# A change to a kernel

A Trainium2 kernel in raw Bass. Each change is traced through the code before it is run; then its result is given, and at the end why.

## The inputs

From the reference program:

~~~python
D_MODEL = 1024
BATCH = 1
SEQ = 512
DEPTH = 1
D_MIX = 2 * D_MODEL
SSD_INNER = D_MIX // 2
SSD_HEAD_DIM = 64
SSD_HEADS = SSD_INNER // SSD_HEAD_DIM
SSD_GROUPS = 2
SSD_HEADS_PER_GROUP = SSD_HEADS // SSD_GROUPS
SSD_STATE = 128
CONV_WIDTH = 4
CONV_DIM = SSD_INNER + 2 * SSD_GROUPS * SSD_STATE
CHUNK = 128
POOL_WINDOWS = (2, 4, 8, 16)
POOL_WIDTH = D_MIX - SSD_INNER
POOL_GROUP_DIM = POOL_WIDTH // len(POOL_WINDOWS)
IN_PROJ_DIM = SSD_INNER + CONV_DIM + SSD_HEADS + POOL_WIDTH
MEM_LEN = 256
XATTN_HEADS = 4
XATTN_HEAD_DIM = D_MODEL // XATTN_HEADS
D_FF = int(math.ceil((8 * D_MODEL / 3) / 256) * 256)
EPS = 1e-6
DEPTH_2 = 2
N_A_LAYERS = DEPTH_2 // 2
N_B_LAYERS = DEPTH_2 - N_A_LAYERS
HEAD_DIM = 64
SB_HEADS = D_MODEL // HEAD_DIM
NSA_HEADS = D_MODEL // HEAD_DIM
NSA_KV_GROUPS = 4
NSA_HPG = NSA_HEADS // NSA_KV_GROUPS
CMP_LEN = 32
CMP_STRIDE = 16
CMP_HIDDEN = 256
SEL_LEN = 64
SEL_TOPK = 16
WINDOW = 512
D_FF_2 = 4 * D_MODEL
ROPE_THETA = 500000.0
def setup_inputs(seed=0):
    out = dict(first_inputs(seed))
    for name, value in second_inputs(seed + 1).items():
        if name != "x":
            out[name + "_2"] = value
    return out
def setup_inputs(seed=0):
    import zlib
    import numpy as np
    out = dict(_drawn_inputs(seed))
    spreads = {}
    factors = {'conv_b': 2.851,
     'd_skip': 6.62,
     'ssd_norm': 4.462,
     'pool_scale': 4.826,
     'xattn_norm': 8.0,
     'mem_norm': 8.0,
     'ffn_norm': 4.197,
     'kv_norm_2': 8.0,
     'cmp_pos_2': 2.78,
     'nsa_gate_b_2': 7.194,
     'final_norm_2': 2.87}
    for name, (base, spread) in spreads.items():
        noise = np.random.default_rng([zlib.crc32(name.encode()), seed]).standard_normal(out[name].shape)
        drawn = base * np.exp(spread * noise) if base else spread * noise
        out[name] = __import__('jax').numpy.asarray(drawn.astype(out[name].dtype))
    for name, factor in factors.items():
        out[name] = (out[name] * factor).astype(out[name].dtype)
    return out
~~~

## The kernel

This version passes the check below. Parts that the changes do not touch are left out, as marked.

~~~python
import concourse.bass as bass
from concourse import mybir
import numpy as np
F = mybir.dt.float32
I32 = mybir.dt.int32
R = mybir.dt.float32r
BF = mybir.dt.bfloat16
ALU = mybir.AluOpType
ACT = mybir.ActivationFunctionType
AX = mybir.AxisListType
S, D, ML = 512, 1024, 256
NEG = -1.0e30
COLS = {}
# ... lines 14 to 32 left out
        at, w = CONST[name]
# ... lines 34 to 46 left out
        at = CONST["CNT"][0] + 16 * n
# ... lines 48 to 51 left out
        at = CONST["NEGM"][0] + 32 * b
# ... lines 53 to 69 left out
class Mark:
    def __init__(self, lane, sem, by=1):
        self.lane, self.sem, self.by, self.n, self.values, self.final = lane, sem, by, 0, {}, False
    def up(self, *key):
        self.n += self.by
        self.lane.last = (self.sem, self.n)
        if key:
            assert not self.final or self.values[key] == self.n, (self.sem.name, key)
            assert self.final or key not in self.values, (self.sem.name, key)
            self.values[key] = self.n
        return self.sem, self.by
    def name(self, *key):
        self.values[key] = self.n
    def at(self, *key):
        if not self.final:
            return self.sem, self.by
        return self.sem, self.values[key]
    def now(self):
        return self.sem, self.n
class Skipped:
    def then_inc(self, sem, by):
        return None
class Engine:
# ... lines 93 to 96 left out
    def wait_ge(self, sem, value):
        if self.seen.get(sem.name, 0) < value:
            self.seen[sem.name] = value
            if self.e is not None:
                self.e.wait_ge(sem, value)
# ... lines 102 to 121 left out
        self.copy = e.copy if e else self.skip
        self.dma_start = e.dma_start if e else self.skip
        self.preload_act_table_set = e.preload_act_table_set if e else self.skip
# ... lines 125 to 139 left out
    def next(self):
        b = self.bufs[self.i % len(self.bufs)]
        self.i += 1
        return b
class Pair:
    def __init__(self, hi, lo):
        self.hi, self.lo = hi, lo
def program(nc, A, cols_d, const_d, out_d):
    NR, NH = 5, 4
# ... lines 149 to 155 left out
    def sb(name, shape, dt=F):
        t = nc.alloc_sbuf_tensor_at(name, shape, dt, offset=base[0])
        base[0] += size(shape, dt)
        assert base[0] <= limit, (name, base[0], limit)
        return t
# ... lines 161 to 163 left out
        def sb(self, name, shape, dt=F):
            t = nc.alloc_sbuf_tensor_at(f"{self.tag}_{name}", shape, dt, offset=self.at)
            self.at += size(shape, dt)
            assert self.at <= limit, (name, self.at, limit)
            return t
    cols = sb("cols", [128, NCOLS])
    cst = sb("cst", [128, CONST["TRI"][0]])
    maskb = sb("maskb", [128, 4, 128], BF)
# ... lines 172 to 174 left out
    H = sb("H", [128, 8, S])
    RAW = [sb(f"raw{i}", [128, 1024]) for i in range(NR)]
    WH = [sb(f"wh{i}", [128, 1024], R) for i in range(NH)]
    WL = [sb(f"wl{i}", [128, 1024], R) for i in range(NH)]
    XAT = base[0]
    X = Pair(sb("XH", [128, 8, S], R), sb("XL", [128, 8, S], R))
# ... lines 181 to 184 left out
    tmp = Ring([Buf(sb(f"tmp{i}", [128, S])) for i in range(4)])
# ... lines 186 to 189 left out
    PS = [Buf(nc.alloc_psum_tensor(f"ps{i}", [128, 512], F)) for i in range(8)]
    psr = Ring(PS[0:7])
    NB = PS[7]
# ... lines 193 to 197 left out
    w_in = [mark(s_, f"weights_in_{i}", 16) for i in range(NR)]
    x_in = [mark(s_, f"x_in_{n}", 16) for n in range(4)]
# ... lines 200 to 203 left out
    w_hi, w_lo = mark(a_, "weights_hi"), mark(v_, "weights_lo")
    x_hi, x_lo = mark(a_, "x_hi"), mark(v_, "x_lo")
    h_new, v_made = mark(v_, "h_new"), mark(v_, "dve_made")
    a_made, g_made = mark(a_, "act_made"), mark(g_, "pool_made")
    act_squared = mark(a_, "act_squared")
    proj, turned = mark(pe_, "projected"), mark(pe_, "turned")
    summed, scored, mixed = mark(pe_, "summed"), mark(pe_, "scored"), mark(pe_, "mixed")
    def col(name, k, n=1, p=128):
        at, _ = COLS[name]
        return cols[0:p, at + k:at + k + n]
    def con(name, p0=0, p1=128, a=0, b=None):
        at, w = CONST[name]
        return cst[p0:p1, at + a:at + (w if b is None else b)]
    use = {}
    def plan(buf, ev, *freed):
        assert ev not in use, ev
        use[ev] = (buf.t, buf.freed)
        buf.freed = list(freed)
    def take(e, ev):
        t, freed = use[ev]
        for m, key in freed:
            e.wait_ge(*m.at(*key))
        return t
    def got(ev):
        return use[ev][0]
    def fence(e, stage):
        for lane in (pe_, v_, a_, g_):
            if lane.ends.get(stage) is not None:
                e.wait_ge(*lane.ends[stage])
    RW, RI, U, UI, plain_units = [], {}, [], {}, set()
    raw_done = {}
    def raw(name, ap):
        RI[name] = len(RW)
        RW.append(ap)
        return RI[name]
    def operand(name, kind, r, shape):
        UI[name] = len(U)
        U.append((kind, r, shape))
        return UI[name]
    def unit(name, ap, plain=False):
        r = raw(name, ap)
        q = operand(name, "unit", r, ap.shape[1:])
# ... lines 246 to 251 stand in the diff
        before = pairs_of.get("last")
        q0 = operand(name + ":22", "odd", b, [4, 128])
        q1 = operand(name + ":1", "unit", a, [8, 128])
        operand(name + ":12", "sum", (name, 0), [8, 128])
        operand(name + ":43", "sum", (name, 1), [8, 128])
        raw_done[b] = [(w_lo, (q0,)), (g_made, ("wsum", name, 1))]
        raw_done[a] = [(w_lo, (q1,)), (g_made, ("wsum", name, 1))]
        pairs_of[name] = (a, b, q0, before)
        pairs_of["last"] = name
    def wcols(w, c0, n=128, r0=0, r1=None):
# ... lines 262 to 269 stand in the diff
    def unit_out_pool(half):
        for o in range(4):
            unit(f"op{half}{o}", wcols(w_out, 256 * o, 256, 1024 + 512 * half, 1536 + 512 * half))
    for k in range(8, 12):
        unit(f"xbc{k}", wcols(w_in_, 1024 + 128 * k))
# ... lines 275 to 279 left out
    for k in range(8):
        unit(f"xbc{k}", wcols(w_in_, 1024 + 128 * k))
# ... lines 282 to 316 left out
        for kind, g, c in ffn_jobs(gated, groups):
# ... lines 318 to 347 left out
        kind, o = r // 2 % 2, r % 2
# ... lines 349 to 363 left out
    def shaped(t, i):
        k, n = U[i][2]
        return t[:, 0:k * n].rearrange("p (k n) -> p k n", k=k)
    def raw_tile(r):
        ap = RW[r]
        k, n = ap.shape[1:]
        return RAW[r % NR][:, 0:k * n].rearrange("p (k n) -> p k n", k=k)
    def wait_source(e, i):
        kind, r, _ = U[i]
        if kind == "sum":
            e.wait_ge(*g_made.at("wsum", *r))
        else:
            e.wait_ge(*w_in[r % NR].at(r))
    def source(i):
        kind, r, _ = U[i]
# ... lines 379 to 381 left out
    def sp_weight(e, r):
        if r >= NR:
            for m, key in raw_done[r - NR]:
                e.wait_ge(*m.at(*key))
        e.dma_start(raw_tile(r), RW[r]).then_inc(*w_in[r % NR].up(r))
    nexts = {}
    def act_weights(e, upto):
        for i in range(nexts["hi"], min(upto + 1, len(U))):
            nexts["hi"] = i + 1
            if i in plain_units:
                continue
            wait_source(e, i)
            if i >= NH:
                e.wait_ge(*proj.at("unit", i - NH))
            e.copy(shaped(WH[i % NH], i), source(i)).then_inc(*w_hi.up(i))
    def dve_weights(e, upto):
        for i in range(nexts["lo"], min(upto + 1, len(U))):
            nexts["lo"] = i + 1
            if i in plain_units:
                continue
            wait_source(e, i)
            e.wait_ge(*w_hi.at(i))
            e.tensor_tensor(shaped(WL[i % NH], i), source(i), shaped(WH[i % NH], i).bitcast(F),
                            ALU.subtract).then_inc(*w_lo.up(i))
    def pool_sums(e, name, turned):
        a, b, q0, before = pairs_of[name]
        ta, tb = raw_tile(a), raw_tile(b)
        e.wait_ge(*w_in[b % NR].at(b))
        if turned:
            e.wait_ge(*x_lo.at("t" + turned, 0))
        elif before:
            e.wait_ge(*w_lo.at(UI[before + ":12"]))
        e.tensor_tensor(SU[0][:, 0:4, :], tb[:, 0::2, :], tb[:, 1::2, :], ALU.add).then_inc(*g_made.up())
        e.wait_ge(*g_made.now())
        e.wait_ge(*w_in[a % NR].at(a))
        e.tensor_tensor(SU[0][:, 4:8, :], SU[0][:, 0:4, :], ta[:, 0::2, :], ALU.subtract).then_inc(
            *g_made.up("wsum", name, 0))
        if turned:
            e.wait_ge(*x_lo.at("t" + turned, 1))
        elif before:
            e.wait_ge(*w_lo.at(UI[before + ":43"]))
# ... lines 423 to 426 left out
    def mm(e, out, a, b, start, stop):
        return e.matmul(out, a, b, start=start, stop=stop, skip_group_check=True)
    def project(e, name, x, tag, out, key, nk=8, c=0, k0=0, n=S, m=128):
        i = UI[name]
        e.wait_ge(*w_lo.at(i))
        wh, wl = shaped(WH[i % NH], i), shaped(WL[i % NH], i)
# ... lines 433 to 441 left out
    def act_hi(e, x, tag, k, src, scale=None, n=S):
        if scale is None:
            e.copy(x.hi[:, k, 0:n], src).then_inc(*x_hi.up(tag, k))
        else:
            e.activation(x.hi[:, k, 0:n], src, ACT.Copy, scale=scale).then_inc(*x_hi.up(tag, k))
    def dve_lo(e, x, tag, k, src, scale=None, n=S):
        hi, lo = x.hi[:, k, 0:n], x.lo[:, k, 0:n]
        e.wait_ge(*x_hi.at(tag, k))
        if scale is None:
            e.tensor_tensor(lo, src, hi.bitcast(F), ALU.subtract).then_inc(*x_lo.up(tag, k))
        else:
            e.scalar_tensor_tensor(lo, src, scale, hi.bitcast(F), ALU.mult, ALU.subtract).then_inc(*x_lo.up(tag, k))
    def turns(e, out, blocks):
        for o, p, src, ident in blocks:
            f = e.transpose(out[0:p, o:o + src.shape[0]], src, ident)
        return f
# ... lines 458 to 485 left out
    def act_square(e, n, k, src):
        e.activation(square_of(e, n, k)[:, :], src, ACT.Square).then_inc(*act_squared.up(n, k))
    def pool_add(e, n, k, squared):
        if k and not lone(n, k):
# ... lines 490 to 494 left out
            e.tensor_tensor(a[:, :], a[:, :], got(("sq", n, k))[:, :], ALU.add).then_inc(*g_made.up("acc", n, k))
# ... lines 496 to 519 left out
    def dve_diag(e, n):
        d = take(e, ("diag", n))
        e.wait_ge(*v_made.at("inv", n))
        e.tensor_tensor(d[:, :].rearrange("p (i c) -> p i c", i=4), con("I").unsqueeze(1).to_broadcast([128, 4, 128]),
                        inv(n).unsqueeze(2).to_broadcast([128, 4, 128]), ALU.mult).then_inc(*v_made.up("diag", n))
# ... lines 525 to 530 left out
    def act_rs(e, n, readers):
        e.wait_ge(*mixed.at("spread", n))
        for m, key in readers:
            e.wait_ge(*m.at(*key))
        e.copy(rs[:, :], got(("spread", n))[:, :]).then_inc(*a_made.up("rs", n))
    def scaled(e, n, dst, bank, p=128):
        e.wait_ge(*a_made.at("rs", n))
        return e.tensor_tensor(dst, bank[0:p, :], rs[0:p, :], ALU.mult)
    def add_h(e, ver, was, o, src):
        e.wait_ge(*h_new.at(was, o))
        e.tensor_tensor(H[:, o, :], H[:, o, :], src, ALU.add).then_inc(*h_new.up(ver, o))
    xt = Phase(PH0, "p0").sb("xt", [128, 4, D])
# ... lines 543 to 547 left out
    def mask_of(name):
        at = CONST[name][0] - CONST["TRI"][0]
        return masks[:, at:at + 128]
    def h_x(k):
# ... lines 552 to 571 stand in the diff
                e.wait_ge(*a_made.at("xsq", i - 1))
            e.activation(xscr[:, :], xt[:, i, :], ACT.Square, accum_out=xsum[:, i:i + 1]).then_inc(*a_made.up("xsq", i))
    def sp_start(e, n):
        e.dma_start(xt[:, :, 256 * n:256 * n + 256], xv[:, :, 256 * n:256 * n + 256]).then_inc(*x_in[n].up(0))
# ... lines 576 to 602 stand in the diff
        e.wait_ge(*cst_in.at(0))
        e.tensor_copy(Ib[:, :], con("I"))
        for n, name in enumerate(("NEGT", "NEGC", "NEGS", "NEGM")):
            e.tensor_copy(maskb[:, n, :], mask_of(name))
# ... lines 607 to 610 left out
    ph = Phase(PH0, "mx")
# ... lines 612 to 623 left out
    pads = Ring([Buf(ph.sb(f"pad{i}", [128, 528])) for i in range(2)])
    dtt = ph.sb("dtt", [128, 10, 64])
    early = Phase(PH0 + 4 * 8 * S * 4, "mv")
    pads5 = Ring(pads.bufs + [Buf(early.sb(f"p{i}", [128, 528])) for i in range(3)])
    sums = Ring([Buf(early.sb(f"s{i}", [128, 528])) for i in range(4)])
# ... lines 629 to 635 stand in the diff
    JM += [("pool", g, m) for g in (2, 3) for m in range(2)]
    JM += [("xbc", 0), ("xbc", 1)]
    JM += [("op", 1, o, m) for o in range(4) for m in range(2)]
    JM += [("xbc", k) for k in range(2, 8)]
    JM += [("z", k) for k in range(8)]
    NM = len(JM) - 5
    LAG = 4
    NZ = {k: NM - 3 + k for k in range(8)}
    NOP = {half: max(n for n, j in enumerate(JM) if j[:2] == ("op", half)) for half in range(2)}
    NPOOL = max(n for n, j in enumerate(JM) if j[0] == "pool")
    def mix_unit(n):
        kind, *a = JM[n]
        return kind + "".join(str(i) for i in (a[:2] if kind == "op" else a[:1]))
    def plan_mix_evict(n):
        kind, *a = JM[n]
# ... lines 651 to 661 left out
    def plan_mix_late(n):
        kind, *a = JM[n]
        if kind == "dt":
            plan(NB, ("dtT",), (v_made, ("dt4",)))
        elif kind == "v":
            plan(tmp.next(), ("vo", n), (x_lo, ("dp", a[0])))
        elif kind == "xbc":
            k = a[0]
            freed = (v_made, ("xc", k)) if k < 8 else (v_made, ("btok", k - 8)) if k < 10 else (a_made, ("cb", k - 10))
            plan(psr.next(), ("turn", n), freed)
    def mix_bank_freed(n):
        kind, *a = JM[n]
        if kind == "pool":
            return x_lo, (f"yp{a[0] // 2}", 2 * (a[0] % 2) + a[1])
        if kind == "op":
            return h_new, (f"p{a[0]}", 2 * a[1] + a[2])
# ... lines 678 to 690 stand in the diff
            for b in late_at(n):
                plan_mix_late(b)
            if n == 23:
                plan(NB, ("dtsum",), (a_made, ("ed",)), (v_made, ("adiff",)))
            if n == 29:
                plan(NB, ("cpT",), (a_made, ("cp",)))
# ... lines 697 to 699 left out
        for cg in NCG[0:3]:
            plan(tmp.next(), ("xd", *cg), (mixed, ("state", *cg)))
        plan(psr.next(), ("mix", NM), mix_bank_freed(NM))
        for n, cg in enumerate(NCG):
            plan(psr.next(), ("state", *cg), (v_made, ("prev", *cg)))
# ... lines 705 to 732 left out
        tmp.i = 0
        plan_mix_out()
    def pe_mix_job(e, n):
        kind, *a = JM[n]
        t = take(e, ("mix", n))
        name, key = mix_unit(n), ("mix", n)
        if kind == "pool":
            g, m = a
            project(e, name, dp, "dp", t[:, :], key, nk=2, c=128 * m, k0=2 * g)
# ... lines 742 to 756 stand in the diff
            t = take(e, ("turn", n))
            e.wait_ge(*a_made.at("conv", k))
            if k >= 10:
# ... lines 760 to 764 left out
            else:
                src = bc[:, k - 8, :] if k >= 8 else xsf[:, k, :]
                f = turns(e, t, [(128 * c, 128, src[:, 128 * c:128 * c + 128], con("I")) for c in range(4)])
                f.then_inc(*turned.up("xbc", k))
# ... lines 769 to 772 left out
    def pe_head_a(e, h):
        t = take(e, ("hs", h))
        e.wait_ge(*a_made.at("cp"))
        mm(e, t[:, :], sel[:, 0, h:h + 1].to_broadcast([48, 128]), cp[:, :], True, False).then_inc(*scored.up("a", h))
# ... lines 777 to 784 left out
    def pe_head_b(e, h):
# ... lines 786 to 794 left out
            f = mm(e, out, xc[:, c, 64 * h:64 * h + 64], sg[:, 128 * c:128 * c + 128], c == 0, c == 0)
            if c:
                f = mm(e, out, prev[:, c - 1, 64 * h:64 * h + 64], eb[:, 128 * c:128 * c + 128], False, True)
# ... lines 798 to 805 stand in the diff
                pe_mix_late(e, b)
            if n == 23:
                t = take(e, ("dtsum",))
                e.wait_ge(*v_made.at("dt"))
                mm(e, t[:, 0:64], con("TU"), tcol(1), True, True).then_inc(*scored.up("acs"))
            if n == 25:
                t = got(("dtsum",))
                e.wait_ge(*v_made.at("acs"))
                mm(e, t[:, 64:128], con("LAST"), tcol(2), True, True).then_inc(*scored.up("last"))
            if n == 29:
# ... lines 816 to 819 left out
                f.then_inc(*turned.up("cp"))
# ... lines 821 to 847 left out
    def act_mix_late(e, n):
# ... lines 849 to 853 left out
        elif kind == "xbc" and a[0] >= 10:
            g = a[0] - 10
            e.wait_ge(*scored.at("cb", g))
            e.copy(cb[:, g, :], got(("turn", n))[:, :]).then_inc(*a_made.up("cb", g))
    def act_mix_tap(e, n):
        kind, *a = JM[n]
        if kind == "xbc":
            k = a[0]
            if k == 0:
                e.wait_ge(*proj.at("mix", NPOOL))
            o, t = take(e, ("co", n)), got(("pad", n))
            e.wait_ge(*v_made.at("scaled", n))
            e.activation(o[:, :], t[:, 13:525], ACT.Copy, scale=col("conv_w", k)).then_inc(*a_made.up("tap", k))
    def act_mix_evict(e, n):
# ... lines 868 to 874 left out
        elif kind == "pool":
            k = 2 * a[0] + a[1]
            e.wait_ge(*proj.at("mix", n))
            if k >= 4:
                e.wait_ge(*proj.at("mix", NOP[0]))
            act_hi(e, yp, f"yp{k // 4}", k % 4, got(("mix", n))[:, :], col("pool_scale", k))
        elif kind == "z":
            e.wait_ge(*v_made.at("scaled", n))
# ... lines 883 to 886 left out
    def act_mix(e):
        for n in range(NM):
            act_weights(e, UI[mix_unit(n)] + 2)
            for b in evicted_at(n):
                if n > 2:
                    act_mix_tap(e, b)
            if n == 0:
                e.wait_ge(*v_made.at("eps"))
# ... lines 895 to 901 stand in the diff
            for b in late_at(n):
                act_mix_late(e, b)
            if n == 18:
# ... lines 905 to 910 left out
            if n == 30:
                e.wait_ge(*turned.at("cp"))
                e.copy(cp[:, :], got(("cpT",))[0:48, :]).then_inc(*a_made.up("cp"))
        act_mix_evict(e, NM - 1)
        act_weights(e, UI[mix_unit(NM)] + 2)
# ... lines 916 to 920 left out
        for h in range(19):
# ... lines 922 to 932 left out
            if h == 16:
                for k in (6, 7):
                    e.wait_ge(*v_made.at("scaled", NZ[k]))
# ... lines 936 to 941 left out
    def act_y(e, j):
        e.wait_ge(*v_made.at("y", j))
        if j == 0:
            e.wait_ge(*proj.at("mix", NZ[7]))
        act_hi(e, X, "y", j, xsf[:, j, :], col("ssd_norm", j))
        act_square(e, "y", j, xsf[:, j, :])
    def dve_mix_evict(e, n):
        kind, *a = JM[n]
        if kind == "pool":
            return
        bank = got(("mix", n))
# ... lines 953 to 959 stand in the diff
        elif kind == "op":
            half, o, m = a
            o = 2 * o + m
            if half == 0:
                e.wait_ge(*h_x(o)[0].at(*h_x(o)[1]))
                e.tensor_tensor(H[:, o, :], H[:, o, :], bank[:, :], ALU.add).then_inc(*h_new.up("p0", o))
            else:
                add_h(e, "p1", "p0", o, bank[:, :])
        elif a[0] < 6:
            t = take(e, ("zt", n))
            scaled(e, "n1", t[:, :], bank).then_inc(*v_made.up("scaled", n))
        else:
            e.wait_ge(*g_made.at("vsum", 7))
            e.wait_ge(*v_made.at("pooled", 7))
            e.wait_ge(*v_made.at("conv", 11))
            e.wait_ge(*a_made.at("conv", 11))
            scaled(e, "n1", zt[:, a[0], :], bank).then_inc(*v_made.up("scaled", n))
    def dve_mix_conv(e, n):
        kind, *a = JM[n]
        if kind == "xbc":
            k = a[0]
            t, o = got(("pad", n)), got(("co", n))
            e.wait_ge(*v_made.at("scaled", n))
            e.wait_ge(*a_made.at("tap", k))
            for j in range(1, 4):
                f = e.scalar_tensor_tensor(o[:, :], t[:, 13 + j:525 + j], col("conv_w", 12 * j + k), o[:, :],
                                           ALU.mult, ALU.add)
                if j < 3:
                    f.then_inc(*v_made.up())
                    e.wait_ge(*v_made.now())
            f.then_inc(*v_made.up("conv", k))
        elif kind == "pool":
            k = 2 * a[0] + a[1]
            e.wait_ge(*proj.at("mix", n))
            dve_lo(e, yp, f"yp{k // 4}", k % 4, got(("mix", n))[:, :], col("pool_scale", k))
    def dve_step(e, part):
        if part == 0:
            e.wait_ge(*turned.at("dt"))
            bias = col("dt_bias", 0, 16).unsqueeze(1).to_broadcast([128, 4, 16])
            e.tensor_tensor(tv(4), got(("dtT",))[:, 0:64].rearrange("p (c h) -> p c h", c=4), bias,
                            ALU.add).then_inc(*v_made.up("dt4"))
        elif part == 1:
            e.wait_ge(*v_made.at("dt4"))
            e.wait_ge(*a_made.at("eabs"))
            e.tensor_scalar(tcol(6), tcol(5), 2.0, None, ALU.add).then_inc(*v_made.up())
            e.wait_ge(*v_made.now())
            e.reciprocal(tcol(6), tcol(6)).then_inc(*v_made.up())
            e.wait_ge(*v_made.now())
            e.tensor_tensor(tcol(5), tcol(5), tcol(6), ALU.mult).then_inc(*v_made.up())
            e.wait_ge(*v_made.now())
            e.tensor_tensor(tcol(6), tcol(5), tcol(5), ALU.mult).then_inc(*v_made.up())
            e.wait_ge(*v_made.now())
            e.tensor_scalar(tcol(7), tcol(6), 2.0 / 15, 2.0 / 13, ALU.mult, ALU.add).then_inc(*v_made.up("poly"))
        else:
            e.wait_ge(*v_made.at("poly"))
            for m in (11, 9, 7) if part == 2 else (5, 3, 1):
                e.tensor_tensor(tcol(7), tcol(7), tcol(6), ALU.mult).then_inc(*v_made.up())
                e.wait_ge(*v_made.now())
                e.tensor_scalar(tcol(7), tcol(7), 2.0 / m, None, ALU.add).then_inc(*v_made.up())
                e.wait_ge(*v_made.now())
            if part == 3:
                e.tensor_tensor(tcol(7), tcol(7), tcol(5), ALU.mult).then_inc(*v_made.up())
                e.wait_ge(*v_made.now())
                e.scalar_tensor_tensor(tcol(0), tcol(4), 0.0, tcol(7), ALU.max, ALU.add).then_inc(*v_made.up())
                e.wait_ge(*v_made.now())
# ... lines 1025 to 1027 left out
    def dve_mix_late(e, n):
        kind, *a = JM[n]
        if kind == "v":
            k = a[0]
            w = 2 << (k // 2)
            src, t = got(("vsum", k)), got(("pad", n))
            e.wait_ge(*g_made.at("vsum", k))
            at = CONST["CNT"][0] + 16 * (k // 2)
            e.tensor_tensor(src[:, 16:16 + w], src[:, 16:16 + w], cst[:, at:at + w], ALU.mult).then_inc(*v_made.up())
            e.wait_ge(*v_made.now())
# ... lines 1038 to 1042 left out
        elif kind == "xbc":
            k = a[0]
            t = got(("turn", n))
            if k < 8:
                e.wait_ge(*turned.at("xbc", k))
                e.wait_ge(*v_made.at("dt"))
                e.wait_ge(*proj.at("mix", NPOOL))
                src = t[:, :].rearrange("p (c j d) -> p c j d", c=4, j=2)
# ... lines 1051 to 1054 left out
            elif k < 10:
                g = k - 8
                e.wait_ge(*turned.at("xbc", k))
                e.tensor_copy(btok[:, :, g, :], t[:, :].rearrange("p (c n) -> p c n", c=4)).then_inc(
                    *v_made.up("btok", g))
    def dve_state(e, c, g):
# ... lines 1061 to 1065 left out
        if c == 0:
            e.wait_ge(*proj.at("mix", NOP[1]))
            e.tensor_copy(dst, bt[:, :]).then_inc(*v_made.up("prev", c, g))
        else:
# ... lines 1070 to 1074 left out
            e.wait_ge(*v_made.now())
            e.tensor_tensor(dst, dst, bt[:, :], ALU.add).then_inc(*v_made.up("prev", c, g))
    def dve_sum_parts(e):
        e.wait_ge(*v_made.at("acs"))
        e.tensor_copy(cpt[:, :, 0:16], tv(2)).then_inc(*v_made.up())
        for n in range(2):
            e.wait_ge(*v_made.now())
            e.tensor_tensor(tv(4), tv(2 + 2 * n), cpt[:, :, 16 * n:16 * n + 16], ALU.subtract).then_inc(*v_made.up())
            e.wait_ge(*v_made.now())
# ... lines 1084 to 1091 left out
    def dve_head_y(e, j):
# ... lines 1093 to 1095 left out
        e.scalar_tensor_tensor(y[:, :], xsf[:, j, :], col("d_skip", j), y[:, :], ALU.mult,
                               ALU.add).then_inc(*v_made.up("yd", j))
# ... lines 1098 to 1100 left out
    def dve_y(e, j):
        e.wait_ge(*v_made.at("y", j))
        dve_lo(e, X, "y", j, xsf[:, j, :], col("ssd_norm", j))
    def dve_mix(e):
        for b in pads5.bufs:
            f = e.memset(b.t[:, 0:16], 0.0)
        f.then_inc(*v_made.up("pads"))
        e.wait_ge(*v_made.at("pads"))
        e.tensor_tensor(sel[:, 0, :], con("I", 0, 48, 0, 16), con("I", 0, 48, 16, 32), ALU.add).then_inc(*v_made.up())
        e.wait_ge(*v_made.now())
# ... lines 1111 to 1126 stand in the diff
                dve_mix_late(e, b)
            if 18 <= n < 22:
                dve_step(e, n - 18)
            if n == 24:
# ... lines 1131 to 1151 left out
        for h in range(19):
            if h < 2:
                dve_weights(e, UI[mix_unit(NM + 3 + h)] + 2)
            if h in (1, 2):
                dve_mix_evict(e, NM + 2 + h)
# ... lines 1157 to 1161 left out
                dve_y(e, (h - 5) // 2)
        dve_y(e, 7)
        v_.end("heads")
        dve_mix_out(e)
# ... lines 1166 to 1173 stand in the diff
                d = halves[n % 2].t if n < k // 2 else take(e, ("vsum", k))
                lo = 2 * step - 1
                f = e.tensor_tensor(d[:, lo:528], src[:, lo:528], src[:, lo - step:528 - step], ALU.add)
                if n < k // 2:
                    f.then_inc(*g_made.up())
                    e.wait_ge(*g_made.now())
                else:
                    f.then_inc(*g_made.up("vsum", k))
                src, step = d, 2 * step
# ... lines 1183 to 1206 left out
    mst = Phase(PH0 + 92672, "mm").sb("mst", [128, 8])
    mt = Phase(PH0 + 4 * 8 * S * 4 + 8192, "mm").sb("mt", [128, 2, D])
# ... lines 1209 to 1227 left out
    def pe_mix_out(e):
        for o in range(8):
# ... lines 1230 to 1235 left out
            for k in CHUNKS[o]:
# ... lines 1237 to 1239 left out
                f.then_inc(*turned.up("mem", k))
        pe_.end("mix")
    def act_mix_out(e):
        fence(e, "heads")
        for o in range(8):
# ... lines 1245 to 1253 left out
            if o >= 1:
                e.wait_ge(*h_new.at("ms", o - 1))
# ... lines 1256 to 1268 left out
            for k in CHUNKS[o]:
                e.wait_ge(*turned.at("mem", k))
                act_hi(e, mp, "mem", k, got(("memT", k))[:, 0:ML], col("mem_norm", k), ML)
        e.wait_ge(*h_new.at("ms", 7))
# ... lines 1273 to 1275 left out
    def dve_out_add(e, o):
        t = take(e, ("mo", o))
        e.wait_ge(*proj.at("ms", o))
        scaled(e, "y", t[:, :], got(("ms", o))).then_inc(*v_made.up("ms", o))
        e.wait_ge(*v_made.at("ms", o))
        add_h(e, "ms", "p1", o, t[:, :])
    def dve_out_lo(e, o):
        e.wait_ge(*h_new.at("ms", o))
        dve_lo(e, XB, "xa", o, H[:, o, :], col("xattn_norm", o))
    def dve_mix_out(e):
        fence(e, "heads")
        for o in range(8):
# ... lines 1288 to 1296 left out
            if o == 2:
                e.wait_ge(*a_made.at("memsq", 1, 1))
                m2 = mst[:, 0:4].rearrange("p (i j) -> p i j", j=2)
                e.tensor_tensor(mst[:, 4:6], m2[:, :, 0], m2[:, :, 1], ALU.add).then_inc(*v_made.up("memsum"))
# ... lines 1301 to 1312 left out
    ph = Phase(PH0 + 2 * 4 * 8 * S + 2 * 4 * 8 * ML, "xa")
# ... lines 1314 to 1322 left out
    def pe_tokens(e, tag, units, x, xtag, width, nt, k2, between={}):
        banks = [take(e, ("tok", tag, t)) for t in range(nt)]
        k = 0
        for n, name in enumerate(units):
            i = UI[name]
            e.wait_ge(*w_lo.at(i))
            wh, wl = shaped(WH[i % NH], i), shaped(WL[i % NH], i)
# ... lines 1330 to 1346 left out
    def act_tokens(e, tag, dst, width, nt, scale=None):
        for t in range(nt):
            e.wait_ge(*proj.at("tok", tag, t))
            src = got(("tok", tag, t))[:, 0:width]
            if scale is None:
                e.copy(dst(t), src).then_inc(*a_made.up("tok", tag, t))
# ... lines 1353 to 1398 left out
    def pe_xattn_q(e, n):
# ... lines 1400 to 1405 left out
        wh, wl = shaped(WH[i % NH], i), shaped(WL[i % NH], i)
# ... lines 1407 to 1414 left out
    def pe_xattn_out(e, o, k0, k1):
# ... lines 1416 to 1418 left out
        wh, wl = shaped(WH[i % NH], i), shaped(WL[i % NH], i)
# ... lines 1420 to 1610 left out
                e.tensor_tensor(lo, got(("xt", b))[:, 0:256].rearrange("p (j t) -> p j t", j=2), hi.bitcast(F),
                                ALU.subtract).then_inc(*x_lo.up("xpt", b))
# ... lines 1613 to 1664 left out
        e.tensor_tensor(t[3], b2[0], t[1], ALU.subtract).then_inc(*g_made.up("turned", tag, j))
# ... lines 1666 to 1672 left out
    class Ffn:
# ... lines 1674 to 1710 left out
                    plan(tiles.next(), (self.tag, "up", c + m), (x_lo, (f"{self.tag}{g}", c + m - self.c0(g))))
# ... lines 1712 to 1714 left out
        def plan(self, late):
            for n, (kind, g, c) in enumerate(self.jobs):
                if self.paired(n):
                    plan(psr.next(), (self.tag, "A", n), (v_made, (self.tag, "sum_b", n)))
                    plan(psr.next(), (self.tag, "C", n), (v_made, (self.tag, "sum_a", n)))
                else:
                    freed = (h_new, (f"{self.tag}{g}", c)) if kind == "down" else (v_made, (self.tag, n))
                    plan(psr.next(), (self.tag, n), freed)
                if n == 1:
                    plan_spread(self.norm)
                if n >= 1:
                    self.plan_evict(n - 1)
                if late and n >= 3 and self.jobs[n - 3][:2] == ("down", self.last):
                    late(self.jobs[n - 3][2])
            if late:
                for k in (5, 6, 7):
                    late(k)
        def product(self, e, n, part, q, w, out, x, first):
            e.wait_ge(*w_lo.at(q))
            wh, wl = shaped(WH[q % NH], q), shaped(WL[q % NH], q)
# ... lines 1735 to 1837 left out
        def act(self, e, before, after, late=None):
# ... lines 1839 to 1923 left out
        def dve(self, e, before, after, late=None):
# ... lines 1925 to 1988 left out
    ph = Phase(XAT, "st")
# ... lines 1990 to 1992 left out
    ph = Phase(PH0 + 32768, "st")
# ... lines 1994 to 2003 left out
    after = [(mixed, ("spread", "one"))]
# ... lines 2005 to 2060 left out
    def pe_stick_qk(e, n):
# ... lines 2062 to 2068 left out
        wh, wl = shaped(WH[i % NH], i), shaped(WL[i % NH], i)
# ... lines 2070 to 2077 left out
    def pe_stick_project(e, o, k0, k1):
# ... lines 2079 to 2081 left out
        wh, wl = shaped(WH[i % NH], i), shaped(WL[i % NH], i)
# ... lines 2083 to 2133 left out
    def pe_first_qk(e):
        banks = [take(e, ("sqk", o)) for o in QK[0:2]]
        for k in range(8):
            e.wait_ge(*x_lo.at("st", k))
            xh, xl = XB.hi[:, k, :], XB.lo[:, k, :]
            for n, o in enumerate(QK[0:2]):
                i = UI[f"sq{o}"]
                e.wait_ge(*w_lo.at(i))
                wh, wl = shaped(WH[i % NH], i), shaped(WL[i % NH], i)
# ... lines 2143 to 2257 left out
        hi, lo = got(("Lh", n)), take(e, ("Ll", n))
# ... lines 2259 to 2268 left out
        hi, lo = sum_parts(n)
# ... lines 2270 to 2278 left out
        hi, lo = got(("Lh", n - 1))[:, :, last], got(("Ll", n - 1))[:, :, last]
# ... lines 2280 to 2293 left out
    def dve_stick(e):
# ... lines 2295 to 2336 left out
        def add(o):
# ... lines 2338 to 2379 left out
    ph = Phase(PH0 + 8 * S * 8, "ns")
# ... lines 2381 to 2383 left out
    ph = Phase(pkl.at, "ns")
# ... lines 2385 to 2510 left out
    def sp_swap(e, key):
        src, made = rotate_src(key)
# ... lines 2513 to 2558 left out
        cc, at = c // 4, 32 * (c % 4)
# ... lines 2560 to 2581 left out
        c, i, kind = NS[n]
# ... lines 2583 to 2586 left out
        k, at = kd[kind], slice(128 * i, 128 * i + 128)
# ... lines 2588 to 2602 left out
        c, kind = G // 2, G % 2
# ... lines 2604 to 2618 left out
    def pe_nsa_tokens(e, kind, half):
# ... lines 2620 to 2622 left out
        wh, wl = shaped(WH[i % NH], i), shaped(WL[i % NH], i)
# ... lines 2624 to 2636 left out
    def pe_last_query(e, half):
# ... lines 2638 to 2640 left out
        wh, wl = shaped(WH[i % NH], i), shaped(WL[i % NH], i)
# ... lines 2642 to 2678 left out
    def pe_nsa(e):
# ... lines 2680 to 2703 left out
        t, src = take(e, ("ngT",)), got(("ng",))
# ... lines 2705 to 2850 left out
        c, i, kind = NS[n]
        w, at = got(("nm", n)), 16 * (1 + kind) + 2 * c
# ... lines 2853 to 2868 left out
    def dve_nsa(e):
# ... lines 2870 to 2872 left out
        def leave(n):
            bank = got(("nkv", n))
# ... lines 2875 to 2943 left out
        e.tensor_tensor(gat[:, :, :], got(("ngT",))[:, 0:192].rearrange("p (i c) -> p i c", i=4),
                        col("gate_b", 0, 48).unsqueeze(1).to_broadcast([128, 4, 48]), ALU.add).then_inc(
# ... lines 2946 to 2948 left out
        for n in range(NN + 9):
# ... lines 2950 to 2953 left out
            if n == 0:
                e.wait_ge(*a_made.at("gate"))
                e.tensor_scalar(gat[:, :, :], gat[:, :, :], 1.0, None, ALU.add).then_inc(*v_made.up())
                e.wait_ge(*v_made.now())
# ... lines 2958 to 2972 left out
            if n in TURN_AT:
                cc = TURN_AT[n]
                e.wait_ge(*turned.at("cp", 1, cc))
# ... lines 2976 to 2983 left out
        def add(o):
# ... lines 2985 to 2989 left out
        def low(o):
            e.wait_ge(*h_new.at("ns", o))
# ... lines 2992 to 3004 left out
        for kind, o in NK:
# ... lines 3006 to 3027 left out
    def act_last(e, k):
        e.activation(hg[:, k, :], H[:, k, :], ACT.Copy, scale=col("final", k)).then_inc(*a_made.up("hg", k))
# ... lines 3030 to 3032 left out
    def pe_late(e, k):
        t = take(e, ("ht", k))
        e.wait_ge(*a_made.at("hg", k))
        turns(e, t, [(128 * i, 128, hg[:, k, 128 * i:128 * i + 128], con("I")) for i in range(4)]).then_inc(
            *turned.up("h", k))
    def act_late(e, k):
        if k % 2 == 0:
            e.wait_ge(*turned.at("h", k))
            e.copy(ot[:, :, 128 * k:128 * k + 128], got(("ht", k))[:, :].rearrange("p (i c) -> p i c", i=4)).then_inc(
                *a_made.up("ht", k))
    def dve_late(e, k):
        if k % 2:
            e.wait_ge(*turned.at("h", k))
# ... lines 3046 to 3118 left out
        fm.pool(e, "ns")
        pool_nsa(e)
        fn.pool(e, "end")
    SWAP_AT = {RI[kv_unit(r + 1)] + 2 + NR: ("k", *NK[r]) for r in range(4)}
# ... lines 3123 to 3132 stand in the diff
                e.dma_start(mt[:, :, :], A["mem"][0].rearrange("(i p) d -> p i d", p=128)).then_inc(*mem_in.up(0))
            if i == RI["nc0"] + 2 + NR:
                sp_nsa(e)
            if i in SWAP_AT:
                sp_swap(e, SWAP_AT[i])
            sp_weight(e, i)
        sp_final(e)
    for _ in range(2):
# ... lines 3141 to 3147 left out
    with nc.Block() as block:
        @block.tensor
        def _(e):
            tensor_program(Tensor(e))
        @block.vector
        def _(e):
            vector_program(Vector(e))
        @block.scalar
        def _(e):
            scalar_program(Scalar(e))
        @block.gpsimd
        def _(e):
            pool_program(Pool(e))
        @block.sync
        def _(e):
# ... lines 3163 to 3169 left out
        at, w = COLS[name]
# ... lines 3171 to 3198 left out
~~~

## The check

Each version is built for the chip and then run in the instruction-level simulator with its race detector on. The run must end, and the outputs must be finite and agree with the reference within bounds. A version can fail by a data race, a semaphore race, a deadlock, NaN or inf, wrong values, a read of memory that it has not written, or a refusal by the build. The simulator fills memory that was never written with NaN and refuses most reads of bytes that still belong to an earlier tile.

## Change 1, to the kernel above

~~~diff
--- before.py
+++ after.py
@@ -246,6 +246,7 @@
         if plain:
             plain_units.add(q)
         raw_done[r] = [(proj, ("unit", q))] if plain else [(w_lo, (q,))]
+        return r
     pairs_of = {}
     def unit_pair(name, ap0, ap1):
         b, a = raw(name + "b", ap1), raw(name + "a", ap0)
@@ -262,8 +263,9 @@
         v = w[r0:(r1 if r1 is not None else w.shape[0]), :].rearrange("(k p) n -> p k n", p=128)
         return v[:, :, c0:c0 + n]
     w_in_, w_out = A["w_in"][0], A["w_out_mix"][0]
-    unit("dt", wcols(w_in_, 2560))
     for k in range(8):
+        if k == 3:
+            raw_done[unit("dt", wcols(w_in_, 2560, 32), plain=True)] = [(v_made, ("dtw",))]
         unit(f"v{k}", wcols(w_in_, 2576 + 128 * k))
     def unit_pool(g):
         unit(f"pool{g}", wcols(A["pool_w"][0, g], 0, 256))
@@ -552,20 +554,26 @@
         return (a_made, ("hx", k)) if k % 2 else (h_new, ("x", k))
     def plan_start():
         for k in range(8):
-            plan(psr.next(), ("x", k), h_x(k))
+            plan(psr.next() if k < 7 else NB, ("x", k), h_x(k), (x_lo, ("mix", k)))
+    def act_keep(e, k):
+        e.copy(H[:, k, :], got(("x", k))[:, :]).then_inc(*a_made.up("hx", k))
+    def dve_keep(e, k):
+        e.tensor_copy(H[:, k, :], got(("x", k))[:, :]).then_inc(*h_new.up("x", k))
     def act_start(e):
         e.dma_start(cst[:, 0:128], const_d[:, 0:128]).then_inc(*eye_in.up(0))
         e.dma_start(cols[:, :], cols_d).then_inc(*cols_in.up(0))
+        e.preload_act_table_set("sqrt_and_others")
+        act_weights(e, 0)
         e.wait_ge(*cols_in.at(0))
         for k in range(8):
-            if k % 2 == 0:
-                e.wait_ge(*turned.at("x", k + 1))
-                e.copy(H[:, k + 1, :], got(("x", k + 1))[:, :]).then_inc(*a_made.up("hx", k + 1))
-            e.wait_ge(*h_x(k)[0].at(*h_x(k)[1]))
-            act_hi(e, X, "mix", k, H[:, k, :], col("mix_norm", k))
-            if k == 3:
-                act_weights(e, 0)
+            e.wait_ge(*turned.at("x", k))
+            act_hi(e, X, "mix", k, got(("x", k))[:, :], col("mix_norm", k))
+            if k == 1:
+                act_keep(e, 1)
         act_weights(e, 1)
+        for k in (3, 5, 7):
+            act_keep(e, k)
+        act_weights(e, 2)
         for i in range(4):
             e.wait_ge(*x_in[3].at(0))
             if i:
@@ -576,27 +584,54 @@
     def sp_constants(e):
         e.dma_start(cst[:, 128:], const_d[:, 128:CONST["TRI"][0]]).then_inc(*cst_in.up(0))
         e.dma_start(masks[:, :], const_d[:, CONST["TRI"][0]:CONST["RC"][0]]).then_inc(*masks_in.up(0))
+    def pe_start_turn(e, k):
+        t = take(e, ("x", k))
+        e.wait_ge(*x_in[k // 2].at(0))
+        f = turns(e, t, [(128 * i, 128, xt[:, i, 128 * k:128 * k + 128], con("I")) for i in range(4)])
+        f.then_inc(*turned.up("x", k))
+    def pe_start_piece(e, k):
+        i = UI["v0"]
+        t = got(("mix", 0)) if k else take(e, ("mix", 0))
+        e.wait_ge(*w_lo.at(i))
+        e.wait_ge(*x_lo.at("mix", k))
+        wh, wl = shaped(WH[i % NH], i), shaped(WL[i % NH], i)
+        mm(e, t[:, :], wh[:, k, :], X.hi[:, k, :], k == 0, False)
+        mm(e, t[:, :], wh[:, k, :], X.lo[:, k, :], False, False)
+        f = mm(e, t[:, :], wl[:, k, :], X.hi[:, k, :], False, k == 7)
+        if k == 7:
+            f.then_inc(*proj.up("mix", 0))
+            if not proj.final:
+                proj.name("unit", i)
     def pe_start(e):
+        e.wait_ge(*v_made.at("awake"))
+        for _ in range(14):
+            mm(e, NB.t[:, :], maskb[:, 0, :], maskb[:, :, :], True, True)
         e.wait_ge(*eye_in.at(0))
-        for k in range(8):
-            t = take(e, ("x", k))
-            e.wait_ge(*x_in[k // 2].at(0))
-            f = turns(e, t, [(128 * i, 128, xt[:, i, 128 * k:128 * k + 128], con("I")) for i in range(4)])
-            f.then_inc(*turned.up("x", k))
+        for k in range(4):
+            pe_start_turn(e, k)
+        pe_start_piece(e, 0)
+        pe_start_piece(e, 1)
+        pe_start_turn(e, 4)
+        pe_start_turn(e, 5)
+        pe_start_piece(e, 2)
+        pe_start_turn(e, 6)
+        pe_start_turn(e, 7)
+        for k in range(3, 8):
+            pe_start_piece(e, k)
     def dve_start(e):
+        e.memset(maskb[:, :, :], 0.0).then_inc(*v_made.up("awake"))
         e.memset(small[:, 0:1], 1e-6)
         e.memset(small[:, 1:2], 1e-5)
         e.memset(small[:, 2:3], 1.0).then_inc(*v_made.up("eps"))
+        dve_weights(e, 0)
         e.wait_ge(*cols_in.at(0))
         for k in range(8):
-            for c in {0: (0, 2), 2: (4,), 4: (6,)}.get(k, ()):
-                e.wait_ge(*turned.at("x", c))
-                e.tensor_copy(H[:, c, :], got(("x", c))[:, :]).then_inc(*h_new.up("x", c))
-            if k == 4:
-                dve_weights(e, 0)
-            e.wait_ge(*h_x(k)[0].at(*h_x(k)[1]))
-            dve_lo(e, X, "mix", k, H[:, k, :], col("mix_norm", k))
+            dve_lo(e, X, "mix", k, got(("x", k))[:, :], col("mix_norm", k))
+            if k == 0:
+                dve_keep(e, 0)
         dve_weights(e, 1)
+        for k in (2, 4, 6):
+            dve_keep(e, k)
         dve_weights(e, 2)
         e.wait_ge(*eye_in.at(0))
         e.wait_ge(*masks_in.at(0))
@@ -629,7 +664,8 @@
     halves = [Buf(ph.sb(f"ps{i}", [128, 528])) for i in range(2)]
     cp, cpt = ph.sb("cp", [48, S], BF), ph.sb("cpt", [128, 4, 48], BF)
     sel = ph.sb("sel", [48, 2, 16], BF)
-    JM = [("dt",)] + [("v", k) for k in range(8)]
+    dsel = ph.sb("dsel", [128, 16])
+    JM = [("v", k) for k in range(3)] + [("dt",)] + [("v", k) for k in range(3, 8)]
     JM += [("xbc", 8), ("xbc", 9), ("pool", 0, 0), ("pool", 0, 1)]
     JM += [("xbc", 10), ("pool", 1, 0), ("pool", 1, 1), ("xbc", 11)]
     JM += [("op", 0, o, m) for o in range(4) for m in range(2)]
@@ -678,13 +714,15 @@
         return v_made, ("scaled", n)
     NCG = [(c, g) for g in range(2) for c in range(3)]
     def evicted_at(n):
-        return range(0) if n < 2 else range(2) if n == 2 else (n - 1,)
+        return range(0) if n < 3 else range(3) if n == 3 else (n - 1,)
     def late_at(n):
         return [j for j in range(n) if n - j == (3 if JM[j][0] == "v" else LAG)]
     def plan_mix():
         for n in range(NM):
             plan(psr.next(), ("mix", n), mix_bank_freed(n))
-            if n == 1:
+            if n == 0:
+                plan(tmp.next(), ("dtw",), (proj, ("mix", JM.index(("dt",)))))
+            if n == 2:
                 plan_spread("n1")
             for b in evicted_at(n):
                 plan_mix_evict(b)
@@ -742,15 +780,35 @@
         elif kind == "op":
             half, o, m = a
             project(e, name, yp, f"yp{half}", t[:, :], key, nk=4, c=128 * m)
+        elif kind == "dt":
+            w = step_weights()
+            e.wait_ge(*v_made.at("dtw"))
+            for k in range(8):
+                e.wait_ge(*h_x(k)[0].at(*h_x(k)[1]))
+            for k in range(8):
+                r = 32 * (k % 4)
+                f = mm(e, t[r:r + 32, :], w[:, k, :], H[:, k, :], k < 4, k >= 4)
+            f.then_inc(*proj.up(*key))
+            if not proj.final:
+                proj.name("unit", UI["dt"])
         else:
             project(e, name, X, "mix", t[:, :], key)
+    def step_weights():
+        return got(("dtw",))[:, 0:256].rearrange("p (k n) -> p k n", k=8)
+    def dve_step_weights(e):
+        r = RI["dt"]
+        take(e, ("dtw",))
+        e.wait_ge(*w_in[r % NR].at(r))
+        e.tensor_tensor(step_weights(), raw_tile(r), col("mix_norm", 0, 8).unsqueeze(2).to_broadcast([128, 8, 32]),
+                        ALU.mult).then_inc(*v_made.up("dtw"))
     def pe_mix_late(e, n):
         kind, *a = JM[n]
         if kind == "dt":
             t = take(e, ("dtT",))
             e.wait_ge(*v_made.at("scaled", n))
             src = got(("dts",))
-            f = turns(e, t, [(16 * i, 128, src[0:16, 128 * i:128 * i + 128], con("I", 0, 16, 0, 16)) for i in range(4)])
+            for i in range(4):
+                f = mm(e, t[:, 16 * i:16 * i + 16], src[:, 128 * i:128 * i + 128], dsel[:, :], True, True)
             f.then_inc(*turned.up("dt"))
         elif kind == "xbc":
             k = a[0]
@@ -798,8 +856,9 @@
         f.then_inc(*mixed.up("y", h))
     def pe_mix(e):
         for n in range(NM):
-            pe_mix_job(e, n)
-            if n == 1:
+            if n:
+                pe_mix_job(e, n)
+            if n == 2:
                 e.wait_ge(*cst_in.at(0))
                 pe_spread(e, "n1")
             for b in late_at(n):
@@ -895,7 +954,7 @@
                 e.wait_ge(*a_made.at("xsq", 3))
                 e.activation(std("n1"), xsum, ACT.Sqrt, bias=EPS[1e-6], scale=1.0 / 1024).then_inc(
                     *a_made.up("root", "n1"))
-            if n == 2:
+            if n == 3:
                 act_rs(e, "n1", [])
             for b in evicted_at(n):
                 act_mix_evict(e, b)
@@ -953,7 +1012,7 @@
         e.wait_ge(*proj.at("mix", n))
         if kind == "dt":
             t = take(e, ("dts",))
-            scaled(e, "n1", t[0:16, :], bank, 16).then_inc(*v_made.up("scaled", n))
+            scaled(e, "n1", t[:, :], bank).then_inc(*v_made.up("scaled", n))
         elif kind in ("v", "xbc"):
             t = take(e, ("pad", n))
             scaled(e, "n1", t[:, 16:528], bank).then_inc(*v_made.up("scaled", n))
@@ -1111,16 +1170,22 @@
         e.tensor_tensor(sel[:, 0, :], sel[:, 0, :], con("I", 0, 48, 32, 48), ALU.add).then_inc(*v_made.up())
         e.wait_ge(*v_made.now())
         e.tensor_scalar(sel[:, 1, :], sel[:, 0, :], -1.0, None, ALU.mult).then_inc(*v_made.up("sel"))
+        e.tensor_tensor(dsel[:, :], con("I", a=0, b=16), con("I", a=32, b=48), ALU.add).then_inc(*v_made.up())
+        for a in (64, 96):
+            e.wait_ge(*v_made.now())
+            e.tensor_tensor(dsel[:, :], dsel[:, :], con("I", a=a, b=a + 16), ALU.add).then_inc(*v_made.up())
         for n in range(NM):
             if n > 2:
-                dve_mix_evict(e, n - 1)
+                dve_mix_evict(e, n - 1 if n > 3 else 0)
             dve_weights(e, UI[mix_unit(n)] + 2)
+            if n == 0:
+                dve_step_weights(e)
             if n == 1:
                 dve_inv(e, "n1")
                 dve_diag(e, "n1")
-            if n == 2:
-                dve_mix_evict(e, 0)
+            if n == 3:
                 dve_mix_evict(e, 1)
+                dve_mix_evict(e, 2)
             for b in evicted_at(n):
                 dve_mix_conv(e, b)
             for b in late_at(n):
@@ -1166,8 +1231,9 @@
     def pool_mix(e):
         e.wait_ge(*v_made.at("pads"))
         for k in range(8):
-            src, step = got(("pad", k + 1)), 1
-            e.wait_ge(*v_made.at("scaled", k + 1))
+            n_v = JM.index(("v", k))
+            src, step = got(("pad", n_v)), 1
+            e.wait_ge(*v_made.at("scaled", n_v))
             if k:
                 e.wait_ge(*g_made.at("vsum", k - 1))
             for n in range(k // 2 + 1):
@@ -3123,10 +3189,11 @@
     SWAP_AT.update({RI[f"nq{o + 1}" if o < 6 else "ng"] + 2 + NR: ("q", o) for o in range(7)})
     SWAP_AT[RI["nq7"] + 3 + NR] = ("q", 7)
     def sync_program(e):
+        sp_weight(e, 0)
         for n in range(4):
             sp_start(e, n)
-        for i in range(len(RW)):
-            if i == 2:
+        for i in range(1, len(RW)):
+            if i == 4:
                 sp_constants(e)
             if i == RI["z7"] + 3 + NR:
                 e.wait_ge(*v_made.at("y", 7))
~~~

### Trace

1. Hunks in order.
- `unit` now returns its raw index `r`.
- Unit `dt` moves after v2, is 32 columns wide and plain, and its `raw_done` is `(v_made, ("dtw",))`.
- Start: x7 goes to NB, and each x bank gains the freer `(x_lo, ("mix", k))`. ACT and DVE split the residual straight from PSUM and copy it to H later.
- PE start: 14 warm-up matmuls from `maskb` into NB, and mix job 0 (v0) cut into pieces between transposes.
- New tile `dsel` [128,16]. JM becomes v0 v1 v2 dt v3..v7.
- `evicted_at` starts at 3, `dtw` takes a `tmp` slot, and the spread moves to n==2.
- The dt job is eight fp32 matmuls in four quadrants, and its late step is a matmul by `dsel`.
- `act_rs`, the dt scaling, DVE eviction order, the Pool's v index and the sync order follow.

2. Raw and unit indices. v0, v1, v2, dt, v3 get r = 0..4 and UI = 0..4. In `raw_done[unit(...)] = [...]`, `unit` runs while the subscript is evaluated, so its own entry is written first and then overwritten by `dtw`. With NR = 5, r = 8 waits `v_made.at("dtw")`, and the only reader of raw 3 is the multiply in `dve_step_weights`. Columns 2560..2591 lie within IN_PROJ_DIM = 1024+1536+16+1024 = 3600. The 16 extra ones are v columns, hence finite.

3. Plain unit and WH slots. `act_weights` skips i = 3. At i = 7 it waits `proj.at("unit", 3)`, which the dt job names by `proj.name("unit", UI["dt"])`. At i = 4 it waits unit 0, named by `pe_start_piece` at k == 7. Both keys exist after the first pass.

4. PSUM ring at start. x0..x6 take PS0..PS6 and x7 takes NB, so `psr.i` is 7 and mix 0 gets PS0. Piece 0 takes it after `h_new("x", 0)` and `x_lo("mix", 0)`, which cover DVE's last reads. ACT's read in `act_hi` precedes the `x_lo`, because `dve_lo` waits `x_hi`. Mix 1 gets PS1 and waits `hx 1` and `x_lo 1`. Mix 2 and 3 wait the matching keeps. No write overtakes a read.

5. Is there a cycle at the start? ACT does weights 0, then hi 0, hi 1 and keep 1, then waits turned x2. DVE does weights 0 (needs `w_hi` 0), lo 0, keep 0, lo 1. PE turns 0..3 with no wait on either's weights, splits or keeps, then piece 0 and piece 1 need lo 0, keep 0 and lo 1, all available. Turns 4 and 5 follow, then piece 2 needs lo 2, then turns 6 and 7. Hi 6 and hi 7 wait only on those. Pieces 3..7 need lo 3..7. The last trip closes: lo 7 needs hi 7, which needs turned x7, issued before piece 3.

6. Do ACT and DVE read one bank together? `act_keep(e, 1)` follows `act_hi` 1, whose increment also releases `dve_lo` 1 on PS1. Nothing orders these two reads, and the same holds for keeps 3, 5 and 7. The Trainium skill's PSUM page says that on silicon even ScalarE-read against VectorE-read in one bank and quadrant raises a collision. In the simulator both are reads with no value change. In time, DVE does keep 0 before lo 1 while ACT does hi 1 and keep 1, and keeps 3, 5, 7 come after hi 7 and weights 1, so overlap is short but not excluded. Whether the detector counts read against read cannot be settled from the code. This stays open as a risk.

7. Warm-up. `memset(maskb)` increments `awake`, and PE waits it before reading. DVE rewrites `maskb` only after lo 7, which waits `x_hi` 7, then turned x7, issued on PE after the warm-up. The skill's TensorE page says matmuls start and complete in program order, so the reads are over. NB receives zeros, then x7 by the same engine with four full blocks. Stationary [128,128] and moving 4x128 give 512 columns, one bank.

8. Piecewise v0. Start is `k == 0` on the first matmul only and stop is at k == 7, three products per k as hi·hi, hi·lo, lo·hi. The transposes between go to PS4, PS5, PS6 and NB, so no start clears PS0's bits. `if n:` in `pe_mix` stops job 0 from running twice.

9. dt job. k = 0..3 start quadrants 0, 32, 64, 96 of bank t, and k = 4..7 accumulate there. The zero region is bank × quadrant written, per the skill, so no group clears another. All 128 rows are written before the full-height `scaled(e, "n1", t[:, :], bank)`. Both operands are fp32. `h_x(k)` is awaited for all eight k, so H is complete. Weights carry `mix_norm` once, and H is the unscaled residual, as `x·mix_norm` was before.

10. `dsel`: I[p,c] + I[p,32+c] + I[p,64+c] + I[p,96+c] is one where p mod 32 == c, c < 16. The first two adds are followed by waits. The last has an increment only, but PE waits the later `v_made.at("scaled", 3)` on the same in-order queue. The product [tokens, 16] sums the four quadrants, equal to the transpose of the complete dt. Each starts on its own 16 columns, and a cleared bit leaves earlier data. The `dts` plan is among left-out lines, and a `tmp` tile would be [128,512].

11. `tmp` slots. `dtw` is 256 of 512 floats, freed by proj mix 3, and later takers wait that. PE job 3 waits only `dtw`, H and its bank. DVE writes `dtw` at n == 0, long before any later slot is needed. The order does not form a cycle.

12. Eviction. At n = 3 DVE evicts 0, then 1 and 2, and at n = 4 it evicts 3 (dt). All need `rs`, copied by ACT at n == 3 after the spread at PE n == 2. DVE has done inv and diag at n == 1. ACT's weights 5 before `act_rs` need proj unit 1 and raw 5, which needs `w_lo` 0, all earlier. PE job 4 needs `w_lo` 4, done by DVE at n = 2, where ACT's hi 4 waits unit 0. Job 5 needs `w_lo` 5, reached after evict 0. Banks for jobs 4..6 are PS4..PS6. Job 7 reuses PS0 after scaled 0. No cycle.

13. Late steps. v0 at n = 3, v1 at 4, v2 at 5, dt and v3 at 7. Pool uses `JM.index(("v", k))` = 0, 1, 2, 4..8 for both `pad` and `scaled`, matching the keys. `dve_step` at 18 is after dt's late. JM keeps its length, so the hooks at 23, 25 and 29 stand.

14. Sync order. Raw 0 first, then x, then raws 1..3, constants at i == 4, then on. None before raw 5 waits, so `masks_in` and `cst_in` arrive. `dsel` adds 64 bytes per partition; the total cannot be formed. Even if it meets `mst`, that tile's writers follow `fence(e, "heads")`, after the dt reads.

15. Weighing. No certain fault. The riskiest new access is the early reuse of PS0 by `pe_start_piece`, closed by `h_x(k), (x_lo, ("mix", k))`. The open risk is the unordered ACT and DVE reads of x banks 1, 3, 5, 7. The forecast is a pass, with a bank conflict as the likeliest alternative.

Verdict before the run: it passes the check (chance of passing: 76 in 100).

### Result

The version failed with a data race.

~~~text
PsumBankConflict: PSUM bank conflict (core 0): DVE READ(ps1) and the earlier Activation READ(ps1) both use PSUM bank 1, partitions 0-31, and nothing orders them: the earlier instruction is Activation instruction #6 and engine DVE is only synchronized with Activation instructions through #5.
Prior Instruction I-19286 : ACT TensorCopy out=[dt.float32@H_55_set+512:[[4096, 128], [1, 512]]] in=[dt.float32@ps1_set:[[512, 128], [1, 512]]]  update:S[act_made]++1
Current Instruction I-14036 : DVE TensorScalarPtr wait:S[x_hi]>=2 out=[dt.float32r@XL_70_set+512:[[4096, 128], [1, 512]]] in=[dt.float32@ps1_set:[[512, 128], [1, 512]], dt.float32@cols_49_set+1:[[284, 128], [1, 1]], dt.float32@XH_69_set+512:[[4096, 128], [1, 512]]] op0=AluOpType.mult reverse0=False op1=AluOpType.subtract reverse1=False apply_transpose=False is_tensor_scalar_addr=False is_scalar_tensor_tensor=True is_tensor_tensor_scan=False negate_second_output=False  update:S[x_lo]++1
~~~

## Why change 1 failed

Another version passed the same check. Against the failing version:

~~~diff
--- before.py
+++ after.py
@@ -556,6 +556,7 @@
         for k in range(8):
             plan(psr.next() if k < 7 else NB, ("x", k), h_x(k), (x_lo, ("mix", k)))
     def act_keep(e, k):
+        e.wait_ge(*x_lo.at("mix", k))
         e.copy(H[:, k, :], got(("x", k))[:, :]).then_inc(*a_made.up("hx", k))
     def dve_keep(e, k):
         e.tensor_copy(H[:, k, :], got(("x", k))[:, :]).then_inc(*h_new.up("x", k))
@@ -568,7 +569,7 @@
         for k in range(8):
             e.wait_ge(*turned.at("x", k))
             act_hi(e, X, "mix", k, got(("x", k))[:, :], col("mix_norm", k))
-            if k == 1:
+            if k == 3:
                 act_keep(e, 1)
         act_weights(e, 1)
         for k in (3, 5, 7):
~~~

`act_hi(e, X, "mix", k, got(("x", k))[:, :], ...)` for k = 1 brings `x_hi` to 2. That releases `dve_lo` 1, which now reads `got(("x", k))` on ps1. ACT's next instruction is `act_keep(e, 1)`, which copies the same bank to H. No edge joins these two reads. The message says so: DVE waits `S[x_hi]>=2` and is synchronized with ACT only through #5, while the keep is #6. Its operands match: a copy from ps1 into H at +512, against a subtract from ps1 into XL at +512.

The deciding rule is in the PSUM page and the message: two engines may not touch one bank and quadrant unordered, reads against reads included. Keeps 3, 5 and 7 have the same gap, since `hi` 7 and weights 1 imply nothing about `lo` 3, 5 or 7.

The line `e.wait_ge(*x_lo.at("mix", k))` in `act_keep` makes each copy wait for DVE's read, and cures all four. In the kernel before the change both engines split from `H[:, k, :]` in SBUF, and one engine alone read each x block in PSUM after `turned`.

A chip would be harmed if the reads overlap: the page measured error 1004 and wrong read data. This kernel was not run on one.

The trace in hindsight. Step 6 found the exact pair and the further keeps, then left it open: "Whether the detector counts read against read cannot be settled from the code." The check's statement already named a race detector, and the PSUM page cited in the same step counts read against read. The step also leaned on time, "overlap is short but not excluded", although a missing edge decides, not duration. `dve_lo` waits only `x_hi.at(tag, k)` and `act_keep` had no wait, so the answer was printed.

Step 15 then wrote "No certain fault" and ranked the PS0 reuse above it, a reuse that step 4 had closed. No semaphore orders the pair on any schedule, and that should have led to a forecast of failure.

Step 12's "Banks for jobs 4..6 are PS4..PS6. Job 7 reuses PS0" is unsupported: `plan_spread("n1")` comes after mix 2, its body is left out, and it may take a ring slot. No other fault was named.

To carry over. When a change makes ScalarE and VectorE both read a PSUM bank and quadrant that one engine used to drain, list every read of that bank and quadrant, later keep-copies included, and demand that each cross-engine pair be ordered, as by a semaphore edge; one unordered pair is a failure, even for reads.
